# A change to a kernel

A Trainium2 kernel in raw Bass. Each change is traced through the code before it is run; then its result is given, and at the end why.

## The inputs

From the reference program:

~~~python
D_MODEL = 1024
BATCH = 1
SEQ = 256
DEPTH = 1
HG_HEADS = 4
HG_KDIM = 128
HG_VDIM = 128
HG_WIDTH = HG_HEADS * HG_KDIM
CHUNK = 32
LRU_WIDTH = 512
LRU_BLOCKS = 8
LRU_BLOCK_DIM = LRU_WIDTH // LRU_BLOCKS
CONV_WIDTH = 4
LRU_C = 8.0
D_MIX = HG_WIDTH + LRU_WIDTH
D_IN = 4 * HG_WIDTH + 2 * LRU_WIDTH
D_FF = -(-8 * D_MODEL // (3 * 256)) * 256
EPS = 1e-6
D_MIX_2 = D_MODEL
HEAD_DIM = 64
RET_WIDTH = D_MIX_2 // 2
SB_WIDTH = D_MIX_2 - RET_WIDTH
N_RET_HEADS = RET_WIDTH // HEAD_DIM
N_SB_HEADS = SB_WIDTH // HEAD_DIM
RET_CHUNK = 128
SB_BLOCK = 128
ROPE_BASE = 10000.0
IN_COLS = 4 * RET_WIDTH + 3 * SB_WIDTH
N_KEYS = 128
N_EXPERTS = N_KEYS * N_KEYS
PEER_HEADS = 8
PEER_TOPK = 16
PEER_QDIM = 256
PEER_HALF = PEER_QDIM // 2
PEER_BLOCK = 128
_drawn_inputs = setup_inputs
def setup_inputs(seed=0):
    out = dict(first_inputs(seed))
    for name, value in second_inputs(seed + 1).items():
        if name != "x":
            out[name + "_2"] = value
    return out
def setup_inputs(seed=0):
    import zlib
    import numpy as np
    out = dict(_drawn_inputs(seed))
    spreads = {}
    factors = {'hg_norm_w': 3.828,
     'lru_ba': 38.463,
     'lru_bx': 24.39,
     'sb_q_gain_2': 2.954,
     'sb_k_gain_2': 2.955,
     'ffn_norm_w': 3.146}
    for name, (base, spread) in spreads.items():
        noise = np.random.default_rng([zlib.crc32(name.encode()), seed]).standard_normal(out[name].shape)
        drawn = base * np.exp(spread * noise) if base else spread * noise
        out[name] = __import__('jax').numpy.asarray(drawn.astype(out[name].dtype))
    for name, factor in factors.items():
        out[name] = (out[name] * factor).astype(out[name].dtype)
    return out
~~~

## The kernel

This version passes the check below. Parts that the changes do not touch are left out, as marked.

~~~python
import math
from contextlib import ExitStack
import numpy as np
import concourse.bass as bass
from concourse import mybir
ALU = mybir.AluOpType
ACT = mybir.ActivationFunctionType
F32 = mybir.dt.float32
F32R = mybir.dt.float32r
U32 = mybir.dt.uint32
I32 = mybir.dt.int32
AX_X = mybir.AxisListType.X
T = 256
D = 1024
KD = D // 128
FF = 2816
NF = FF // 128
CH = 32
NCH = T // CH
LRU_C = 8.0
EPS = 1e-6
SLOTS = 16
WS = 6
NEXP = 16384
NEG = -3.0e38
VEC = {}
_at = 0
for _name, _n in (("mix", 8), ("ffn", 8), ("fin", 8), ("n1", 8), ("n2", 8), ("conv", 16), ("convb", 4), ("ba", 4),
                  ("bx", 4), ("la", 4), ("lb0", 4), ("lb1", 4), ("hgn", 1), ("retg", 4), ("sbq", 1), ("sbk", 1),
                  ("sbo", 1), ("adab", 48), ("c", 8)):
    VEC[_name] = (_at, _n)
    _at += _n
NVEC = _at
CST = {}
# ... lines 35 to 39 left out
NCST = _at
def shape_constants():
    c = np.zeros((128, NCST), np.float32)
    def put(name, a):
        s, n = CST[name]
        c[:, s:s + n] = np.asarray(a, np.float32).reshape(128, n)
# ... lines 46 to 59 left out
    put("iota", np.tile(np.arange(16), (128, 1)))
# ... lines 61 to 71 left out
    def __init__(self, sem):
        self.sem, self.n, self.items, self.past = sem, 0, [], {}
    def wait(self, *tickets):
        for sem, v in tickets:
            if self.past.get(sem.num, 0) < v:
                self.past[sem.num] = v
                self.items.append(lambda e, sem=sem, v=v: e.wait_ge(sem, v))
    def quiet(self, fn, *tickets):
        self.wait(*tickets)
        self.items.append(fn)
    def do(self, fn, *tickets):
        self.wait(*tickets)
        self.n += 1
        self.items.append(lambda e: fn(e).then_inc(self.sem, 1))
        return self.sem, self.n
    def run(self, eng):
        for f in self.items:
            f(eng)
def build(nc, xT, vecs, cst, decay, pos, w_in, w_out, w_gu, w_down, ada, w_in2, w_out2, w_q, w_iv, w_sv, w_rv, subk, lru_w,
          peer_down, peer_up, out):
    ctx = ExitStack()
    with ctx:
        def sb(name, n, dt=F32):
            return ctx.enter_context(nc.sbuf_tensor(name, [128, n], dt))
        def sem(name):
            return ctx.enter_context(nc.semaphore(name))
        with nc.sbuf_tensor("ring_lo", [128, SLOTS * 1024], F32R) as ring_lo, \
                nc.sbuf_tensor("skip0", [128, 2 * 1024], F32), \
                nc.sbuf_tensor("more_lo", [128, 12 * 1024], F32R) as more_lo, \
                nc.sbuf_tensor("ahi", [128, 4 * T], F32R) as ahi, nc.sbuf_tensor("alo", [128, 4 * T], F32R) as alo:
            pass
        ring_sb = sb("ring_sb", SLOTS * 1024)
        NBLK = 14
# ... lines 105 to 118 left out
        stdt = sb("stdt", 512)
        small = sb("small", 256)
        idsb = sb("idsb", 256, U32)
        tiu = sb("tiu", 32, U32)
        bcu = sb("bcu", 16, U32)
        abu = sb("abu", 32, U32)
        pb = [ctx.enter_context(nc.psum_tensor(f"pb{i}", [128, 512], F32)) for i in range(8)]
        def blk(i, n=1024):
            return arena[:, i * 1024:i * 1024 + n]
        def v3(ap, m):
            return ap.rearrange("p (n m) -> p n m", m=m)
        def half(ap, i):
            return ap[:, i * 512:(i + 1) * 512]
        def one_(ap, h):
            return ap[:, h * T:(h + 1) * T]
        def c_(name):
            s, n = CST[name]
            return cs[:, s:s + n]
        def vc(name, j=0, n=1):
            s = VEC[name][0] + j
            return vv[:, s:s + n]
        P = Queue(sem("s_pe"))
        V = Queue(sem("s_dve"))
        A = Queue(sem("s_act"))
        G = Queue(sem("s_pool"))
        SY = Queue(sem("s_sp"))
# ... lines 145 to 149 left out
        def act(o, i, f, *t, **kw):
            return A.do(lambda e: e.activation(o, i, f, **kw), *t)
        def tt(o, a, b, op, *t):
            return V.do(lambda e: e.tensor_tensor(o, a, b, op), *t)
        def ts(o, a, s1, op0, *t, s2=None, op1=None):
            if op1 is None:
                return V.do(lambda e: e.tensor_scalar(o, a, s1, None, op0), *t)
            return V.do(lambda e: e.tensor_scalar(o, a, s1, s2, op0, op1), *t)
        def stt(o, a, s, b, op0, op1, *t):
            return V.do(lambda e: e.scalar_tensor_tensor(out=o, in0=a, scalar=s, in1=b, op0=op0, op1=op1), *t)
        def vcopy(o, i, *t):
            return V.do(lambda e: e.tensor_copy(o, i), *t)
        def recip(o, i, *t):
            return V.do(lambda e: e.reciprocal(o, i), *t)
        def mm(o, l, r, start, stop, *t, sig=False, skip=False):
            fn = lambda e: e.matmul(o, l, r, start=start, stop=stop, skip_group_check=skip)
            return P.do(fn, *t) if sig else P.quiet(fn, *t)
        def table(name):
            A.quiet(lambda e: e.preload_act_table_set(name))
        MUL, ADD, SUB, MAX, MIN = ALU.mult, ALU.add, ALU.subtract, ALU.max, ALU.min
        LNEXP, SIGM = "natural_log_exp_and_others", "sigmoid_and_others"
        readers = [[] for _ in range(8)]
        turn = [0]
        ringset = [[0, 1, 2, 3]]
        def bank(i=None):
            if i is None:
                i = ringset[0][turn[0] % len(ringset[0])]
                turn[0] += 1
            P.wait(*readers[i])
            readers[i] = []
            return i
        units, freed, place, nth, before = [], {}, [], [], []
        last, cyc = {}, [0]
        def unit(src, where=None):
            if where is None:
                where = cyc[0] % SLOTS
                cyc[0] += 1
            u = len(units)
            units.append(src)
            place.append(where)
            before.append(last.get(where))
            nth.append(1 if before[u] is None else nth[before[u]] + 1)
            last[where] = u
            return u
        def slot(u):
            return ring_sb[:, place[u] * 1024:(place[u] + 1) * 1024]
        def landed(u):
            return s_slot[place[u]], 16 * nth[u]
        groups, ngroup, nsplit = [], [0], [0]
        wsp, wfree = {}, [[] for _ in range(WS)]
        def split_unit(u):
            s = nsplit[0] % WS
            hi, lo = whi[:, s * 1024:(s + 1) * 1024], ring_lo[:, place[u] * 1024:(place[u] + 1) * 1024]
            th = act(hi, slot(u), ACT.Copy, landed(u), *wfree[s])
            q = V if nsplit[0] % 4 == 3 or u in U_wq[4:] else G
            tl = q.do(lambda e: e.tensor_tensor(lo, slot(u), hi.bitcast(F32), SUB), landed(u), th)
            wsp[u] = (s, hi, lo, th, tl)
            nsplit[0] += 1
        def used(u, tk):
            wfree[wsp[u][0]] = [tk]
            freed[u] = [tk]
            held[0] -= 1
        held = [0]
        def ahead(first=None, n=None):
            first = ngroup[0] if first is None else first
            for g in range(first, len(groups) if n is None else first + n):
                new = [u for u in groups[g] if u not in wsp]
                if held[0] + len(new) > WS:
                    break
                for u in new:
                    split_unit(u)
                held[0] += len(new)
        def take(us):
            assert groups[ngroup[0]] == us
            ngroup[0] += 1
            ahead(ngroup[0] - 1)
        class Halves:
            def __init__(self, hi, lo):
                self.hi, self.lo, self.th, self.tl = hi, lo, {}, {}
        X = Halves(lambda k: one_(xhi, k), lambda k: one_(xlo, k))
        def split_x(k, src, t, h=X, slot_k=None, free=()):
            j = k if slot_k is None else slot_k
            h.th[k] = act(h.hi(j), src, ACT.Copy, t, *free)
            h.tl[k] = V.do(lambda e: e.tensor_tensor(h.lo(j), src, h.hi(j).bitcast(F32), SUB), h.th[k], t, *free)
        def products(o, u, c, ks, h, hk, start, stop, sig, skip=False):
            s, hi, lo, th, tl = wsp[u]
            P.wait(th)
            for i, k in enumerate(ks):
                mm(o, hi[:, c(k)], h.hi(hk(k)), start and i == 0, False, h.th[k], skip=skip)
                mm(o, hi[:, c(k)], h.lo(hk(k)), False, False, h.tl[k], skip=skip)
            for i, k in enumerate(ks):
                last = i == len(ks) - 1
                tk = mm(o, lo[:, c(k)], h.hi(hk(k)), False, stop and last, tl, sig=sig and last, skip=skip)
            return tk
        kc = lambda k: slice(k * 128, (k + 1) * 128)
        same = lambda k: k
        steps = []
        def hooks(n=1):
            for _ in range(n):
                if steps:
                    steps.pop(0)()
        def gemm(us, fresh=False, mid=None):
            take(us)
            b = bank()
            if fresh:
                for k in range(KD):
                    for i, u in enumerate(us):
                        tk = products(one_(pb[b], i), u, kc, [k], X, same, k == 0 and i == 0, k == KD - 1, True, skip=True)
                for u in us:
                    used(u, tk)
                return b, tk
            for i, u in enumerate(us):
                tk = products(one_(pb[b], i), u, kc, range(KD), X, same, True, True, True)
                used(u, tk)
                if i == 0:
                    (mid or hooks)()
            return b, tk
        def gemm_tok(us4):
            bs = [bank(), bank()]
            for p in range(2):
                us = us4[2 * p:2 * p + 2]
                take(us)
                if p:
                    hooks()
                for i, u in enumerate(us):
                    s, hi, lo, th, tl = wsp[u]
                    P.wait(th)
                    for kk in range(2):
                        k, cols = 4 * p + 2 * i + kk, slice(kk * 512, (kk + 1) * 512)
                        for tile in range(2):
                            o, tok = pb[bs[tile]][:, :], slice(tile * 128, (tile + 1) * 128)
                            mm(o, X.hi(k)[:, tok], hi[:, cols], k == 0, False, X.th[k])
                            mm(o, X.lo(k)[:, tok], hi[:, cols], False, False, X.tl[k])
                            tk = mm(o, X.hi(k)[:, tok], lo[:, cols], False, k == KD - 1, tl, sig=True)
                    used(u, tk)
            return bs, tk
        for i in range(4):
            SY.quiet(lambda e, i=i: e.dma_start(half(hT, i), half(xT, i)).then_inc(s_x[i], 16))
        A.quiet(lambda e: e.dma_start(cs[:, :], cst).then_inc(s_ld[0], 16))
        A.quiet(lambda e: e.dma_start(vv[:, :], vecs).then_inc(s_ld[3], 16))
        posi = xn[:, 1024:1024 + T].bitcast(I32)
        A.quiet(lambda e: e.dma_start(posi, pos.to_broadcast([128, T])).then_inc(s_ld[2], 16))
        L_cst, L_pos, L_vec = (s_ld[0], 16), (s_ld[2], 16), (s_ld[3], 16)
        def pairs(us):
            for i in range(0, len(us), 2):
                groups.append(us[i:i + 2])
            return us
        U_f = pairs([unit(w_in[4 + i]) for i in range(4)])
        U_qq = pairs([unit(w_in[i]) for i in range(4)])
        U_lx = pairs([unit(w_in[16 + i]) for i in range(4)])
        U_lw = unit(lru_w)
        U_i = pairs([unit(w_iv[i]) for i in range(4)])
        U_lg = pairs([unit(w_in[20 + i]) for i in range(4)])
        U_g = pairs([unit(w_in[12 + i]) for i in range(4)])
        U_wo = pairs([unit(w_out[i]) for i in range(8)])
        U_gate, U_up, U_ada, U_dn, ada_at = [], [], [], [], []
        for j in range(NF + 2):
            if j < NF:
                U_gate.append(unit(w_gu[j]))
                U_up.append(unit(w_gu[NF + j]))
                groups.append([U_gate[j], U_up[j]])
            n = len(U_ada)
            for _ in range(min(48 - n, 3)):
                k, c = len(U_ada) // 6, len(U_ada) % 6
                U_ada.append(unit(ada[k * 128:(k + 1) * 128, c * 1024:(c + 1) * 1024]))
            ada_at.append(range(n, len(U_ada)))
            if j >= 2:
                U_dn.append(unit(w_down[j - 2]))
                if j < NF:
                    groups.append([U_dn[j - 2]])
        groups.append(U_dn[NF - 2:])
        U_sq = pairs([unit(w_in2[16 + i]) for i in range(4)])
        U_sk = pairs([unit(w_in2[20 + i]) for i in range(4)])
        U_sv = pairs([unit(w_sv[i]) for i in range(4)])
        U_rq = pairs([unit(w_in2[i]) for i in range(4)])
        U_rk = pairs([unit(w_in2[4 + i]) for i in range(4)])
        U_rv = pairs([unit(w_rv[i]) for i in range(4)])
        U_dec = [unit(decay[:, 0:1024]), unit(decay[:, 1024:2048])]
        U_rg = pairs([unit(w_in2[12 + i]) for i in range(4)])
        U_wo2 = pairs([unit(w_out2[i]) for i in range(8)])
        U_wq = pairs([unit(w_q[i], (cyc[0] + i % 8) % SLOTS) for i in range(16)])
        hk = lambda k: one_(hT, k)
        xk = lambda k: one_(xn, k)
        class Squares:
            def __init__(self, cols2=None):
                self.cols2, self.late, self.prev = cols2, None, {}
            def feed(self, k, t, free=()):
                s = 0 if k == 0 else 2 + (k - 1) % 6
                o = one_(sq, s)
                ta = act(o, hk(k), ACT.Square, t, *free, *self.prev.get(s, []))
                self.settle()
                self.late = (k, s, o, ta, free)
            def settle(self):
                if self.late is None:
                    return
                k, s, o, ta, free = self.late
                a1, a2 = one_(sq, 0), one_(sq, 1)
                self.late = None
                if k == KD - 1:
                    self.end = [ta]
                    if self.cols2 is not None:
                        self.end.append(ts(one_(sq, s + 1), o, self.cols2(k), MUL, ta, *self.prev[s + 1]))
                    return
                self.t = ta if k == 0 else tt(a1, a1, o, ADD, ta, self.t)
                if self.cols2 is not None:
                    if k == 0:
                        self.t = self.t2 = ts(a2, o, self.cols2(k), MUL, ta, *free)
                    else:
                        self.t2 = stt(a2, o, self.cols2(k), a2, MUL, ADD, ta, self.t2)
                self.prev[s] = [self.t] + ([self.t2] if self.cols2 is not None else [])
            def total(self):
                self.settle()
                self.b = bank()
                n = T if self.cols2 is None else 2 * T
                t = [self.t] if self.cols2 is None else [self.t, self.t2]
                mm(pb[self.b][:, 0:n], c_("ones"), sq[:, 0:n], True, False, *t)
                self.t = mm(pb[self.b][:, 0:n], c_("ones"), sq[:, 2 * T:2 * T + n], False, True, *self.end, sig=True)
            def rstd(self, free=()):
                self.total()
                t = act(stdt[:, 0:T], pb[self.b][:, 0:T], ACT.Ln, self.t, *free, scale=1.0 / D, bias=c_("eps"))
                readers[self.b] = [t]
                return t
        def inv_root(o, i, *t):
            return act(o, i, ACT.Exp, *t, scale=-0.5)
        def normed(squares, scale, shift, dst, t, t_free, h=X, full=False):
            def low(k, th):
                if shift is None:
                    return V.do(lambda e: e.tensor_tensor(h.lo(k), dst(k), h.hi(k).bitcast(F32), SUB), th, *t_free)
                return stt(h.lo(k), dst(k), shift(k), h.hi(k).bitcast(F32), ADD, SUB, th, *t_free)
            for k in range(KD):
                tk = stt(dst(k), hk(k), scale(k), t[0], MUL, MUL, t[1], *t_free)
                if shift is None:
                    h.th[k] = act(h.hi(k), dst(k), ACT.Copy, tk, *t_free)
                else:
# ... lines 384 to 398 left out
        t_pos = vcopy(cosT[:, :], posi, L_pos)
        normed(s0, lambda k: vc("mix", k), None, xk, (one_(rstd, 0), t_r0), (t_pos,))
        fin2 = small[:, 128:136]
        t_fin2 = tt(fin2, vc("fin", 0, 8), vc("fin", 0, 8), MUL)
        lbm, e0, e1, lbd, oml = (small[:, 4 * i:4 * i + 4] for i in range(5))
        sp, su, sp_acc, nsp = (small[:, 20 + 8 * i:24 + 8 * i] for i in range(4))
        cs8 = small[:, 52:60]
        w2_ = small[:, 60:64]
        t = tt(lbm, vc("lb0", 0, 4), vc("lb1", 0, 4), MAX)
        ta = tt(e0, vc("lb0", 0, 4), lbm, SUB, t)
        tb = tt(e1, vc("lb1", 0, 4), lbm, SUB, t)
        t_ = ts(sp, vc("la", 0, 4), -1.0, MUL)
        t_ = tt(su, vc("la", 0, 4), sp, MAX, t_)
        ta = act(e0, e0, ACT.Exp, ta)
        tb = act(e1, e1, ACT.Exp, tb)
# ... lines 414 to 418 left out
        def softplus_table():
# ... lines 420 to 428 left out
            t = ts(sp, sp, 0.0, MAX, t)
            t = stt(sp, sp_acc, 2.0, sp, MUL, ADD, t)
            return ts(nsp, sp, -LRU_C, MUL, t)
        def rope_tables():
            ang, kk_, rr_ = cosT[:, :], one_(stdt, 0), one_(stdt, 1)
            MAGIC = 12582912.0
            t = ts(ang, ang, c_("invf"), MUL, t_pos, t_r0)
            t = ts(kk_, ang, 1.0 / (2 * math.pi), MUL, t, s2=MAGIC, op1=ADD)
            t = ts(kk_, kk_, -MAGIC, ADD, t)
            c1 = 6.28125
            c2 = float(np.float32(round((2 * math.pi - c1) * 2 ** 21) / 2 ** 21))
            c3 = 2 * math.pi - c1 - c2
            for cc in (c1, c2, c3):
                t = stt(ang, kk_, -cc, ang, MUL, ADD, t)
            PI_ = 3.1415925
            t = ts(ang, ang, PI_, MIN, t, s2=-PI_, op1=MAX)
            t1 = act(sinT[:, :], ang, ACT.Sin, t)
            t2 = act(rr_, ang, ACT.Sin, t, scale=0.5)
            t = tt(rr_, rr_, rr_, MUL, t2)
            return [t1, ts(cosT[:, :], rr_, -2.0, MUL, t, t1, s2=1.0, op1=ADD)]
        sf, ff, kk, lf, bb, eb, kdec, qs, qdec, vtok, kstT, scT = (blk(i) for i in range(12))
        Sst = arena[:, 12 * 1024:14 * 1024]
        lx, xc, lg, gs = xn[:, 0:1024], xn[:, 1024:2048], bb, qs
        t_X = [*X.th.values(), *X.tl.values()]
        table(SIGM)
        t_z = V.do(lambda e: e.memset(scT, 0.0))
# ... lines 455 to 465 left out
        for i in range(2):
# ... lines 467 to 471 left out
            if i == 0:
                t_cs = act(cs8, vc("c", 0, 8), ACT.Sigmoid)
                t_c = tt(cs8, cs8, vc("c", 0, 8), MUL, t_cs)
        table(LNEXP)
        t_lf = act(lf, ff, ACT.Ln, *t_f)
# ... lines 477 to 488 left out
        for i in range(2):
# ... lines 490 to 492 left out
            for j in (2 * i, 2 * i + 1):
                tj = ts(one_(xc, j), one_(lx, j), vc("conv", 12 + j), MUL, t, *t_X, s2=vc("convb", j), op1=ADD)
                for tap in (2, 1, 0):
                    s = 3 - tap
                    tj = stt(xc[:, j * T + s:(j + 1) * T], lx[:, j * T:(j + 1) * T - s], vc("conv", tap * 4 + j),
                             xc[:, j * T + s:(j + 1) * T], MUL, ADD, tj)
                t_xc.append(tj)
# ... lines 500 to 511 left out
        for tile in range(2):
            b = bank(6 + tile)
            for h in range(4):
                s = slice(h * T + tile * 128, h * T + tile * 128 + 128)
                tk = mm(pb[b][:, h * 128:(h + 1) * 128], kdec[:, s], qdec[:, s], True, True, t_kd, t_qd, sig=True)
            t = V.do(lambda e, o=v3(half(scT, tile), 128), i=v3(pb[b][:, :], 128): e.copy_predicated(o, hgm, i), tk, t_z)
            readers[b] = [t]
# ... lines 519 to 525 left out
        for hp in range(2):
            b = bank(6 + hp)
            for hh in range(2):
                h = 2 * hp + hh
                for tile in range(2):
                    mm(pb[b][:, hh * T + tile * 128:hh * T + tile * 128 + 128],
                       vtok[:, tile * 512 + h * 128:tile * 512 + h * 128 + 128],
                       scT[:, tile * 512 + h * 128:tile * 512 + h * 128 + 128], hh == 0 and tile == 0, False,
                       t_sc[tile], t_v[tile], skip=True)
        t_S, t_in = [None] * NCH, [None] * NCH
        NS = 4
        def Sof(c):
            return Sst[:, (c % NS) * 512:(c % NS + 1) * 512]
        def state_step(c):
            b = bank(4 + c % 2)
            tile, r = c // 4, 32 * (c % 4)
            for h in range(4):
                tk = mm(pb[b][:, h * 128:(h + 1) * 128], kstT[r:r + 32, tile * 512 + h * 128:tile * 512 + h * 128 + 128],
                        vtok[r:r + 32, tile * 512 + h * 128:tile * 512 + h * 128 + 128], True, True,
                        t_kT[tile], t_v[tile], sig=h == 3)
            fr = [t_in[c + 1 - NS]] if c + 1 - NS >= 1 else []
            if c == 0:
                t = vcopy(Sof(1), pb[b][:, :], tk)
            else:
                for h in range(4):
                    hs = slice(h * 128, (h + 1) * 128)
                    t = stt(Sof(c + 1)[:, hs], Sof(c)[:, hs], eb[:, h * T + c * CH + CH - 1:h * T + c * CH + CH],
                            pb[b][:, hs], MUL, ADD, tk, t_S[c], t_eb, *fr)
            readers[b] = [t]
            t_S[c + 1] = t
        def inter_step(c):
            if c == 0:
                return
            for h in range(4):
                tk = mm(pb[6 + h // 2][:, (h % 2) * T + c * CH:(h % 2) * T + (c + 1) * CH],
                        Sof(c)[:, h * 128:(h + 1) * 128], qdec[:, h * T + c * CH:h * T + (c + 1) * CH],
                        False, c == NCH - 1, t_S[c], sig=h == 3, skip=True)
            t_in[c] = tk
        def lru_gates():
            t_r, t_ig = [], []
            for gi, (dst, bias, lst) in enumerate(((ff, "ba", t_r), (lf, "bx", t_ig))):
                for i in range(2):
                    b = bank()
                    for jj in range(2):
                        j = 2 * i + jj
                        tk = mm(one_(pb[b], jj), slot(U_lw)[:, (gi * 4 + j) * 128:(gi * 4 + j + 1) * 128],
                                one_(xc, j), True, True, landed(U_lw), t_xc[j], sig=True)
                    for jj in range(2):
                        j = 2 * i + jj
                        t = act(one_(dst, j), one_(pb[b], jj), ACT.Sigmoid, tk, t_k, t_lf, t_b, bias=vc(bias, j))
                        lst.append(t)
                    readers[b] = [t]
# ... lines 578 to 588 left out
        for i in range(2):
# ... lines 590 to 596 left out
            t = act(g_, g_, ACT.Tanh, t, scale=math.sqrt(2.0 / math.pi))
            t = stt(g_, g_, 1.0, x_, ADD, MUL, t)
            t_lg.append(ts(g_, g_, 0.5, MUL, t))
            inter_step(2 * i + 1)
# ... lines 601 to 603 left out
        t = tt(la_, a_, a_, MUL, t_a, t_th)
        t = stt(la_, la_, 1.0, th_, ADD, MUL, t)
        t = act(la_, la_, ACT.Sqrt, t)
        t_bi = tt(la_, la_, ig_, MUL, t, t_i)
# ... lines 608 to 622 left out
        M = Halves(X.hi, X.lo)
# ... lines 624 to 629 left out
        def hg_norm():
            for hp in range(2):
                b = bank(4 + hp)
                tk = mm(pb[b][:, :], c_("ones"), half(sq, hp), True, True, tq[hp], sig=True)
                t = act(half(stdt, 0), pb[b][:, :], ACT.Ln, tk, *tm[-1:], scale=1.0 / 128, bias=c_("eps"))
                readers[b] = [t]
                t = inv_root(half(rstd, 0), half(stdt, 0), t, *tm[-1:])
                t = stt(half(eb, hp), pb[6 + hp][:, :], vc("hgn"), half(rstd, 0), MUL, MUL, t, t_in[NCH - 1], tq[hp], *t_S[1:])
                readers[6 + hp] = [t]
                tm.append(t)
                t = tt(half(eb, hp), half(eb, hp), half(gs, hp), MUL, t, t_gs[hp])
                for k in (2 * hp, 2 * hp + 1):
                    split_x(k, one_(eb, k), t, M, free=(t_win,))
        def residual(us, h, first, squares, between, gate=None, free=()):
            rest = [k for k in range(KD) if k not in first]
            us = [us[2 * i:2 * i + 2] for i in range(4)]
            bs = []
            for i in range(3):
                take(us[i])
                bs.append(bank())
                for j, u in enumerate(us[i]):
                    products(one_(pb[bs[i]], j), u, kc, first, h, same, j == 0, False, False, skip=True)
                if i == 0:
                    between()
            for i in range(4):
                if i == 3:
                    take(us[3])
                    bs.append(bank())
                    for j, u in enumerate(us[3]):
                        products(one_(pb[bs[3]], j), u, kc, first, h, same, j == 0, False, False, skip=True)
                for j, u in enumerate(us[i]):
                    tk = products(one_(pb[bs[i]], j), u, kc, rest, h, same, False, True, True, skip=True)
                    used(u, tk)
                for j in range(2):
                    k = 2 * i + j
                    if gate is None:
                        tv = tt(hk(k), hk(k), one_(pb[bs[i]], j), ADD, tk)
                    else:
                        tv = stt(hk(k), one_(pb[bs[i]], j), gate(k), hk(k), MUL, ADD, tk)
                    squares.feed(k, tv, free)
                readers[bs[i]] = [tv]
                if i < 2:
                    ahead()
            return tk
        X.th, X.tl = {}, {}
        s1 = Squares()
        tp = residual(U_wo, M, [4, 5, 6, 7], s1, hg_norm, free=tm)
        t = s1.rstd()
        t = inv_root(one_(rstd, 0), one_(stdt, 0), t)
        normed(s1, lambda k: vc("ffn", k), None, xk, (one_(rstd, 0), t), (tp, t_y), h=X)
        accm, acch, accl = arena[:, 2 * 1024:8 * 1024], more_lo[:, 6 * 1024:], more_lo[:, 0:6 * 1024]
        sgm = [arena[:, i * T:(i + 1) * T] for i in range(4)]
        atk = Halves(lambda j: one_(ahi, j), lambda j: one_(alo, j))
        table(SIGM)
        t_rope = rope_tables()
        table(SIGM)
        ringset[0] = [0, 1, 2]
        for b in range(4, 8):
            bank(b)
        t_dn = [None] * NF
        def ada_part(n):
            k, c = n // 6, n % 6
            o, u = accm[:, c * 1024:(c + 1) * 1024], U_ada[n]
            if k == 0:
                t = ts(o, slot(u), cs8[:, 0:1], MUL, landed(u), t_c, *tm)
            else:
                t = stt(o, slot(u), cs8[:, k:k + 1], o, MUL, ADD, landed(u), t_ac[c])
            freed[u] = [t]
            t_ac[c] = t
            if k == KD - 1:
                ada_late.append(c)
        def ada_split():
            if ada_late:
                c = ada_late.pop(0)
                o, hi, lo = (a[:, c * 1024:(c + 1) * 1024] for a in (accm, acch, accl))
                t = act(hi, o, ACT.Copy, t_ac[c])
                t_ac[c] = V.do(lambda e: e.tensor_tensor(lo, o, hi.bitcast(F32), SUB), t)
        ada_late = []
        t_ac = {}
        s2 = Squares(lambda k: fin2[:, k:k + 1])
        for j in range(NF + 2):
            if j < NF:
                b, tk = gemm([U_gate[j], U_up[j]], j == 0)
                s = sgm[j % 4]
                fr = [atk.th[j - 4], atk.tl[j - 4]] if j >= 4 else []
                t = act(s, one_(pb[b], 0), ACT.Sigmoid, tk, *fr, *t_ac.values() if j < 4 else ())
                t = tt(s, one_(pb[b], 0), s, MUL, t)
                t = tt(s, s, one_(pb[b], 1), MUL, t)
                readers[b] = [t]
                split_x(j, s, t, atk, slot_k=j % 4, free=[t_dn[j - 4]] if j >= 4 else [])
            ada_split()
            for n in ada_at[j]:
                ada_part(n)
            if 2 <= j < NF:
                k = j - 2
                take([U_dn[k]])
                for n in range(8):
                    tk = products(one_(pb[4 + n // 2], n % 2), U_dn[k], lambda _, n=n: kc(n), [k], atk, lambda k: k % 4,
                                  k == 0 and n % 2 == 0, False, n == 7, skip=True)
                used(U_dn[k], tk)
                t_dn[k] = tk
        t_ffn = t
        mod = small[:, 64:112]
        def ada_sums(c0, c1):
            b = bank()
            for n in range(c0, c1):
                for part in (acch, accl):
                    tk = mm(pb[b][:, 2 * n:2 * n + 2], part[:, n * 128:(n + 1) * 128], one_r[:, :], part is acch, part is accl,
                            *t_ac.values(), sig=n == c1 - 1 and part is accl)
            def take_sums():
                both = pb[b][:, 0:96].rearrange("p (n c) -> p n c", c=2)[:, :, 0]
                readers[b] = [tt(mod[:, c0:c1], both[:, c0:c1], vc("adab", c0, c1 - c0), ADD, tk)]
                return readers[b][0]
            return take_sums
        ringset[0] = [0, 1, 2, 3]
        t_mod = ada_sums(0, 24)()
        g1s, g2s = small[:, 112:120], small[:, 120:128]
        t1 = stt(g1s, mod[:, 8:16], 1.0, vc("n1", 0, 8), ADD, MUL, t_mod)
        t1 = tt(g1s, g1s, vc("fin", 0, 8), MUL, t1)
        t_mods = [t1, t_mod]
        table(LNEXP)
        take(U_dn[NF - 2:])
        for i in range(4):
            for n in (2 * i, 2 * i + 1):
                for k in (NF - 2, NF - 1):
                    tk = products(one_(pb[4 + i], n % 2), U_dn[k], lambda _, n=n: kc(n), [k], atk, lambda k: k % 4,
                                  False, k == NF - 1, True, skip=True)
            for n in (2 * i, 2 * i + 1):
                tv = tt(hk(n), hk(n), one_(pb[4 + i], n % 2), ADD, tk)
                s2.feed(n, tv, (t_fin2,))
            readers[4 + i] = [tv]
        for u in U_dn[NF - 2:]:
            used(u, tk)
        ringset[0] = [0, 1, 2, 3]
        t_gu = tk
        sub = [subk_sb[:, 0:1024], subk_sb[:, 1024:2048]]
        for i in range(2):
            A.quiet(lambda e, i=i: e.dma_start(sub[i], subk[:, i * 1024:(i + 1) * 1024]).then_inc(s_ld[4], 16), tk)
        L_sub = s_ld[4], 32
        r1, r2 = one_(rstd, 0), one_(rstd, 1)
        s2.total()
        s12 = pb[s2.b]
        t1 = vcopy(one_(stdt, 0), s12[:, 0:T], s2.t)
        t = stt(one_(stdt, 1), one_(stdt, 0), EPS, s12[:, T:2 * T], MUL, ADD, t1)
        readers[s2.b] = [t]
        t = act(one_(stdt, 1), one_(stdt, 1), ACT.Ln, t, scale=1.0 / D, bias=c_("eps2"))
        t_rr = inv_root(r2, one_(stdt, 1), t)
        t1 = act(one_(stdt, 0), one_(stdt, 0), ACT.Ln, t1, t, scale=1.0 / D, bias=c_("eps"))
        t_r1 = inv_root(r1, one_(stdt, 0), t1)
        late_sums = ada_sums(24, 48)
        normed(s2, lambda k: g1s[:, k:k + 1], lambda k: mod[:, k:k + 1], xk, (r2, t_rr), (*t_mods, t_gu, s2.t))
        t_X = [*X.th.values(), *X.tl.values()]
        t_x1 = [stt(hk(k), hk(k), vc("fin", k), r1, MUL, MUL, t_r1, *t_X) for k in range(KD)]
        t_mod2 = late_sums()
        t_g2s = stt(g2s, mod[:, 32:40], 1.0, vc("n2", 0, 8), ADD, MUL, t_mod2)
        rq2, rk2, sbq, sbk, rv, sv, rgs = (blk(i) for i in range(7))
        scR = [arena[:, 7 * 1024 + i * 384:7 * 1024 + (i + 1) * 384] for i in range(4)]
        w9 = 9 * 1024 - 512
        az, be, st = ([arena[:, w9 + (3 * a + i) * 384:w9 + (3 * a + i + 1) * 384] for i in range(3)] for a in range(3))
        raw, tmp, yr, ys = sq[:, 0:1024], sq[:, 1024:2048], xn[:, 0:1024], xn[:, 1024:2048]
        cb = cosT[:, :].unsqueeze(1).broadcast_to([128, 2, T])
        sb_ = sinT[:, :].unsqueeze(1).broadcast_to([128, 2, T])
        t_tmp = {0: s2.t, 1: s2.t}
        t_raw = {0: s2.t, 1: s2.t}
        def rope(us, dst):
            done = []
            def turn(i, t):
                b2 = bank()
                tk = mm(pb[b2][:, :], c_("rot"), half(raw, i), True, True, t, sig=True)
                ta = tt(v3(half(dst, i), T), v3(half(raw, i), T), cb, MUL, t, *t_rope, *t_ac.values())
                t = tt(v3(half(raw, i), T), v3(pb[b2][:, :], T), sb_, MUL, tk, ta)
                readers[b2] = [t]
                t_raw[i] = tt(half(dst, i), half(dst, i), half(raw, i), ADD, t)
                done.append(t_raw[i])
            for i in range(2):
                b, tk = gemm(us[2 * i:2 * i + 2])
                t = act(half(raw, i), pb[b][:, :], ACT.Copy, tk, t_raw[i])
                readers[b] = [t]
                hooks()
                steps.insert(0, lambda i=i, t=t: turn(i, t))
            return done
        def group_rms(src, gain, i, dst, *t):
            tq = act(half(tmp, i), src, ACT.Square, t_tmp[i], *t)
            b = bank()
            tk = mm(pb[b][:, :], c_("bd64"), half(tmp, i), True, True, tq, sig=True)
            ta = act(half(tmp, i), pb[b][:, :], ACT.Ln, tk, bias=c_("eps"))
            readers[b] = [ta]
            tr = inv_root(half(tmp, i), half(tmp, i), ta)
            t_tmp[i] = stt(dst, src, gain, half(tmp, i), MUL, MUL, tr)
            return t_tmp[i]
        def head_scores(kT, qT, h, t):
            r, j = 64 * (h % 2), h // 2
            b = bank()
            mm(pb[b][:, 0:T], kT[r:r + 64, j * T:j * T + 128], qT[r:r + 64, j * T:(j + 1) * T], True, True, *t)
            tk = mm(pb[b][:, T:T + 128], kT[r:r + 64, j * T + 128:(j + 1) * T], qT[r:r + 64, j * T + 128:(j + 1) * T],
                    True, True, sig=True)
            return b, tk
        def head_out(w, v, h, b, t):
            r, o = 64 * (h % 2), (h // 2 % 2) * T
            mm(pb[b][r:r + 64, o:o + T], v[:, h * 64:(h + 1) * 64], w[:, 0:T], True, False, *t, skip=True)
            return mm(pb[b][r:r + 64, o + 128:o + T], v[:, 512 + h * 64:512 + (h + 1) * 64], w[:, T:T + 128],
                      False, True, sig=True, skip=True)
        def normed_heads(us, dst, gain):
            done = []
            for i in range(2):
                b, tk = gemm(us[2 * i:2 * i + 2], us is U_sq and i == 0)
                t = act(half(dst, i), pb[b][:, :], ACT.Copy, tk, *t_ac.values())
                readers[b] = [t]
                steps.append(lambda i=i, t=t: done.append(group_rms(half(dst, i), gain, i, half(dst, i), t)))
            return done
        def token_major(us, dst):
            done = []
            bs, tk = gemm_tok(us)
            for tile in range(2):
                t = act(half(dst, tile), pb[bs[tile]][:, :], ACT.Copy, tk, *t_ac.values())
                readers[bs[tile]] = [t]
                done.append(t)
            return done
        t_sq = normed_heads(U_sq, sbq, vc("sbq"))
        t_sk = normed_heads(U_sk, sbk, vc("sbk"))
        t_sv = token_major(U_sv, sv)
        sbm = c_("sbm").unsqueeze(1).broadcast_to([128, 2, 128])
        def diag(ap):
            return bass.AP(ap.tensor, ap.offset, [ap.ap[0], [256, 2], [1, 128]])
        t_be, t_st, t_w, t_ys, t_cum = {}, {}, {}, {}, {}
        def sb_logits(h):
            n = h % 3
            b, tk = head_scores(sbk, sbq, h, [*t_sq, *t_sk])
            t_abs = act(az[n], pb[b][:, 0:384], ACT.Abs, tk, *([t_ys[h - 3]] if h >= 3 else [s2.t]), scale=0.125)
            t = act(az[n], az[n], ACT.Exp, t_abs, scale=-1.0)
            t = act(az[n], az[n], ACT.Ln, t, bias=c_("one"))
            tb = ts(be[n], pb[b][:, 0:384], 0.125, MUL, t_abs, *([t_w[h - 3]] if h >= 3 else []), s2=0.0, op1=MIN)
            tb = tt(be[n], be[n], az[n], SUB, tb, t)
            t = stt(st[n], pb[b][:, 0:384], -0.125, be[n], MUL, ADD, tb, *([t_cum[h - 3]] if h >= 3 else []))
            readers[b] = [t]
            t_be[h] = tb
            t_st[h] = tt(diag(st[n]), diag(st[n]), sbm, MUL, t)
        def sb_weights(h):
            n = h % 3
            b = bank()
            mm(pb[b][:, 0:384], c_("tri"), st[n], True, False, t_st[h], skip=True)
            tk = mm(pb[b][:, 128:256], c_("ones"), st[n][:, 256:384], False, True, sig=True, skip=True)
            t_cum[h] = tk
            t = tt(be[n], be[n], pb[b][:, 0:384], ADD, tk, t_be[h])
            readers[b] = [t]
            t = act(az[n], be[n], ACT.Exp, t)
            t_w[h] = tt(diag(az[n]), diag(az[n]), sbm, MUL, t)
        def sb_out(h):
            if h % 4 == 0:
                bank(6 + h // 4)
            t_ys[h] = head_out(az[h % 3], sv, h, 6 + h // 4, [t_w[h], *t_sv])
        def sb_step(i):
            if i < 8:
                sb_logits(i)
            if 1 <= i <= 8:
                sb_weights(i - 1)
            if 2 <= i:
                sb_out(i - 2)
        M = Halves(X.hi, X.lo)
        t_sbn = {}
        def sb_norm(i):
            t = act(half(ys, i), pb[6 + i][:, :], ACT.Copy, t_ys[4 * i + 3], *t_X)
            readers[6 + i] = [t]
            t_sbn[i] = group_rms(half(ys, i), vc("sbo"), i, half(ys, i), t)
        steps += [lambda i=i: sb_step(i) for i in range(10)]
        steps += [lambda i=i: sb_norm(i) for i in range(2)]
# ... lines 896 to 903 left out
        def ret_scores(h):
            b, tk = head_scores(rk2, rq2, h, [*t_rq, *t_rk])
            dec = slot(U_dec[h // 4])[:, (h % 4) * T:(h % 4 + 1) * T]
            w = scR[h % 4]
            fr = [t_yr[h - 4]] if h >= 4 else []
            tt(w[:, 0:T], pb[b][:, 0:T], dec, MUL, tk, landed(U_dec[h // 4]), *fr)
            t = tt(w[:, T:T + 128], pb[b][:, T:T + 128], dec[:, 0:128], MUL)
            readers[b] = [t]
            t_scR[h] = t
            freed[U_dec[h // 4]] = [t]
        def ret_out(h):
            if h % 4 == 0:
                bank(4 + h // 4)
            t_yr[h] = head_out(scR[h % 4], rv, h, 4 + h // 4, [t_scR[h], *t_rv])
        t_rg = []
        t_yc = {}
        def ret_mean(i):
            t = act(half(yr, i), pb[4 + i][:, :], ACT.Copy, t_yr[4 * i + 3], *t_X)
            readers[4 + i] = [t]
            b = bank()
            tk = mm(pb[b][:, :], c_("bd64"), half(yr, i), True, True, t, sig=True)
            t = tt(half(yr, i), half(yr, i), pb[b][:, :], SUB, tk)
            readers[b] = [t]
            t_yc[i] = t
        def ret_norm(i):
            tq = act(half(tmp, i), half(yr, i), ACT.Square, t_yc[i], t_tmp[i])
            b = bank()
            tk = mm(pb[b][:, :], c_("bd64"), half(tmp, i), True, True, tq, sig=True)
            ta = act(half(tmp, i), pb[b][:, :], ACT.Ln, tk, bias=c_("eps"))
            readers[b] = [ta]
            t_tmp[i] = inv_root(half(tmp, i), half(tmp, i), ta)
# ... lines 935 to 938 left out
        b, tk = gemm(U_rg[0:2])
        t_rg0 = act(half(rgs, 0), pb[b][:, :], ACT.Copy, tk, *t_ac.values())
        readers[b] = [t_rg0]
        for h in range(4, 8):
# ... lines 943 to 949 left out
        def ret_norms():
            for i in range(2):
                ret_norm(i)
                for k in (2 * i, 2 * i + 1):
                    t_yc[i] = stt(one_(yr, k), one_(yr, k), vc("retg", k), one_(tmp, k), MUL, MUL, t_tmp[i])
            table(SIGM)
            t = act(half(raw, 0), half(rgs, 0), ACT.Sigmoid, t_rg0, t_raw[0])
            t_rg.append(tt(half(rgs, 0), half(rgs, 0), half(raw, 0), MUL, t))
# ... lines 958 to 962 left out
        t = act(half(raw, 1), pb[b][:, :], ACT.Sigmoid, tk, t_raw[1])
        t = tt(half(rgs, 1), pb[b][:, :], half(raw, 1), MUL, t, *t_ac.values())
        readers[b] = [t]
        t_rg.append(t)
        table(LNEXP)
        def gated():
            late = None
            for k in range(4):
                t = tt(one_(yr, k), one_(yr, k), one_(rgs, k), MUL, t_yc[k // 2], t_rg[k // 2])
                M.th[k] = act(M.hi(k), one_(yr, k), ACT.Copy, t, t_win2)
                if late is not None:
                    low(late, t)
                late = k
            low(late, t)
        def low(k, t):
            M.tl[k] = V.do(lambda e: e.tensor_tensor(M.lo(k), one_(yr, k), M.hi(k).bitcast(F32), SUB), M.th[k], t, t_win2)
        s3 = Squares()
        tp = residual(U_wo2, M, [4, 5, 6, 7], s3, gated, gate=lambda k: mod[:, 16 + k:17 + k],
                      free=(*t_x1, *t_tmp.values(), *t_rg))
        t = s3.rstd()
        t = inv_root(one_(rstd, 0), one_(stdt, 0), t)
        X = Halves(X.hi, X.lo)
        t_h2 = normed(s3, lambda k: g2s[:, k:k + 1], lambda k: mod[:, 24 + k:25 + k], xk, (one_(rstd, 0), t),
                      (tp, *M.tl.values(), *M.th.values(), t_g2s), h=X, full=True)
        t_X = [*t_h2]
        SC = [blk(0, 2048), blk(2, 2048)]
# ... lines 989 to 1002 left out
        def query(h, mid):
            b, tk = gemm(U_wq[2 * h:2 * h + 2], h == 0, mid)
            t = act(qry[h % 2], pb[b][:, :], ACT.Copy, tk, s3.t, *([t_sco[h - 2]] if h >= 2 else []))
            readers[b] = [t]
            t_qry[h] = t
        t_qry = {}
        def scores(h):
            b = bank()
            for tile in range(2):
                for p in range(2):
                    c = (2 * h + p) % 8
                    tk = mm(pb[b][:, (2 * tile + p) * 128:(2 * tile + p + 1) * 128],
                            qry[h % 2][:, p * T + tile * 128:p * T + tile * 128 + 128], sub[h // 4][:, c * 128:(c + 1) * 128],
                            True, True, t_qry[h], L_sub, sig=True)
            t_sco[h] = tk
            for tile in range(2):
# ... lines 1019 to 1021 left out
        def turned(src, dst, tile, t0, free=()):
            lst = []
            for g in range(2):
                b = bank()
                for n in range(4):
                    fn = lambda e, o=pb[b][:, n * 128:(n + 1) * 128], \
                        i=src(4 * g + n)[:, tile * 128:(tile + 1) * 128]: e.transpose(o, i, c_("ident"))
                    tk = P.do(fn, *t0)
                t = act(dst[:, g * 512:(g + 1) * 512], pb[b][:, :], ACT.Copy, tk, *free)
                readers[b] = [t]
                lst.append(t)
            return lst
        def gate_rows():
            lst = []
            for g in range(2):
                b = bank()
                for n in range(4):
                    k = 4 * g + n
                    t = ts(dg[:, k * 128:(k + 1) * 128], c_("ident"), mod[:, 40 + k:41 + k], MUL, s3.t)
                    tk = mm(pb[b][:, n * 128:(n + 1) * 128], c_("ones"), dg[:, k * 128:(k + 1) * 128], True, True, t,
                            sig=True)
                t = act(g2b[:, g * 512:(g + 1) * 512], pb[b][:, :], ACT.Copy, tk, t_sco[7])
                readers[b] = [t]
                lst.append(t)
            return lst
        def top16(src, tmp_, vals, idx, *t):
            t1 = V.do(lambda e: e.max(vals[:, 0:8], src), *t)
            V.do(lambda e: e.max_index(idx[:, 0:8], vals[:, 0:8], src), t1)
            t1 = V.do(lambda e: e.match_replace(tmp_, vals[:, 0:8], src, NEG), t1)
            t1 = V.do(lambda e: e.max(vals[:, 8:16], tmp_), t1)
            return V.do(lambda e: e.max_index(idx[:, 8:16], vals[:, 8:16], tmp_), t1)
        t_ids, t_gt = {}, {}
        def choose(n):
# ... lines 1055 to 1073 left out
            t = V.do(lambda e: e.tensor_reduce(iab, v3(eq, 16), AX_X, ADD), t)
            t_ids[n] = stt(idsb[:, n * 16:(n + 1) * 16], iab[:, 0:16], 128.0, iab[:, 16:32], MUL, ADD, t)
            tr = recip(ssum, ssum, te)
            t = ts(gts[:, n * 16:(n + 1) * 16], exn, ssum, MUL, tr)
# ... lines 1078 to 1081 left out
        fifo = [(p, freed[last[p]]) for p in others] + [(SLOTS + i, t_X) for i in range(3)]
        row_uses = [0] * len(rows_at)
        def gather(table_, col, tk_ids):
            s, free = fifo.pop(0)
            o = rows_at[s]
            row_uses[s] += 1
            G.quiet(lambda e: e.indirect_dma_start(
                o, None, table_, bass.IndirectOffsetOnAxis(ap=idsb[:, col:col + 1], axis=0)).then_inc(s_row[s], 16),
                tk_ids, *free)
            return s, o, (s_row[s], 16 * row_uses[s])
        R = 4
        NB = 256 // R
        BPC = 16 // R
        downs = {}
        t_mmu = {}
        def down_rows(i):
            downs[i] = [gather(peer_down, i * R + j, t_ids[i // BPC]) for j in range(R)]
        def down_dots(i):
            tile = i // (NB // 2)
            for j in range(R):
                s, o, tl = downs[i][j]
                col = i * R + j
                t = V.do(lambda e, o=o, col=col, tile=tile: e.tensor_tensor_reduce(
                    o, o, h2t[tile], 1.0, 0.0, MUL, ADD, aa[:, col:col + 1]), tl, *t_h2t[tile])
                fifo.append((s, [t]))
            return act(ae[:, i * R:i * R + R], aa[:, i * R:i * R + R], ACT.Gelu, t)
        def weights_of(i, te):
            cols = slice(i * R, i * R + R)
            t = tt(ae[:, cols], ae[:, cols], gts[:, cols], MUL, te, t_gt[i // BPC][1])
            return [act(dgr[col % 16], c_("ident"), ACT.Copy, t, *([t_mmu[col - 16]] if col >= 16 else []),
                        scale=ae[:, col:col + 1]) for col in range(i * R, i * R + R)]
        ups = {}
        def prepare(i):
            if i + 1 < NB and i + 1 not in downs:
                down_rows(i + 1)
            te = down_dots(i)
            if i % BPC == 1 and i // BPC + 2 < 16:
                choose(i // BPC + 2)
            t_dg = weights_of(i, te)
            ups[i] = [(*gather(peer_up, i * R + j, t_ids[i // BPC]), t_dg[j]) for j in range(R)]
        def add_rows(i):
            tile = i // (NB // 2)
            for j in range(R):
# ... lines 1125 to 1130 left out
                mm(pb[4 + 2 * tile][:, :], dgr[col % 16], o[:, 0:512], first, end, tl, t_d)
                tk = mm(pb[5 + 2 * tile][:, :], dgr[col % 16], o[:, 512:1024], first, end, sig=True)
                t_mmu[col] = tk
                fifo.append((s, [tk]))
            return tk
        def finish(tile, tk):
            for g in range(2):
                gsl = slice(g * 512, (g + 1) * 512)
                t = tt(dg[:, 0:512], pb[4 + 2 * tile + g][:, :], g2b[:, gsl], MUL, tk, *t_g2, (V.sem, V.n))
                t = tt(x2t[:, gsl], x2t[:, gsl], dg[:, 0:512], ADD, t, *t_x2t)
            A.quiet(lambda e: e.dma_start(out[tile * 128:(tile + 1) * 128, :], x2t).then_inc(s_out, 16), t)
# ... lines 1142 to 1167 left out
        for u, src in enumerate(units):
            SY.quiet(lambda e, u=u, src=src: e.dma_start(slot(u), src).then_inc(s_slot[place[u]], 16),
                     *(freed[before[u]] if before[u] is not None else []))
        SY.wait((s_out, 32))
        block = ctx.enter_context(nc.Block())
        @block.sync
        def _(e):
            SY.run(e)
        @block.gpsimd
        def _(e):
            G.run(e)
        @block.scalar
        def _(e):
            A.run(e)
        @block.vector
        def _(e):
            V.run(e)
        @block.tensor
        def _(e):
            P.run(e)
def kernel(**inputs):
# ... lines 1189 to 1193 left out
    def fm(v):
        return v.reshape(-1, 128).T
    def units(w):
        n = w.shape[1] // 128
        return _np.ascontiguousarray(w.reshape(8, 128, n, 128).transpose(2, 1, 0, 3)).reshape(n, 128, 1024)
    def rows(w):
        return _np.ascontiguousarray(w.reshape(4, 2, 128, 512).transpose(0, 2, 1, 3)).reshape(4, 128, 1024)
    def twice(v):
        return _np.concatenate([v.reshape(-1), v.reshape(-1)]).reshape(128, 1)
# ... lines 1203 to 1228 left out
    for name, v in arrays.items():
        v = _np.ascontiguousarray(v)
        feed[f"in_{name}"] = v
        args.append(nc.dram_tensor(f"in_{name}", v.shape, _mybir.dt.from_np(v.dtype), kind="ExternalInput").ap())
    o = nc.dram_tensor("out_0", (256, 1024), _mybir.dt.float32, kind="ExternalOutput").ap()
# ... lines 1234 to 1237 left out
~~~

## The check

Each version is built for the chip and then run in the instruction-level simulator with its race detector on. The run must end, and the outputs must be finite and agree with the reference within bounds. A version can fail by a data race, a semaphore race, a deadlock, NaN or inf, wrong values, a read of memory that it has not written, or a refusal by the build. The simulator fills memory that was never written with NaN and refuses most reads of bytes that still belong to an earlier tile.

## Change 1, to the kernel above

~~~diff
--- before.py
+++ after.py
@@ -302,6 +302,8 @@
         U_lg = pairs([unit(w_in[20 + i]) for i in range(4)])
         U_g = pairs([unit(w_in[12 + i]) for i in range(4)])
         U_wo = pairs([unit(w_out[i]) for i in range(8)])
+        def ada_kc(n):
+            return n % 24 // 3, n // 24 * 3 + n % 3
         U_gate, U_up, U_ada, U_dn, ada_at = [], [], [], [], []
         for j in range(NF + 2):
             if j < NF:
@@ -309,8 +311,8 @@
                 U_up.append(unit(w_gu[NF + j]))
                 groups.append([U_gate[j], U_up[j]])
             n = len(U_ada)
-            for _ in range(min(48 - n, 3)):
-                k, c = len(U_ada) // 6, len(U_ada) % 6
+            for _ in range(min(48 - n, 2 + (j < 2))):
+                k, c = ada_kc(len(U_ada))
                 U_ada.append(unit(ada[k * 128:(k + 1) * 128, c * 1024:(c + 1) * 1024]))
             ada_at.append(range(n, len(U_ada)))
             if j >= 2:
@@ -688,7 +690,7 @@
             bank(b)
         t_dn = [None] * NF
         def ada_part(n):
-            k, c = n // 6, n % 6
+            k, c = ada_kc(n)
             o, u = accm[:, c * 1024:(c + 1) * 1024], U_ada[n]
             if k == 0:
                 t = ts(o, slot(u), cs8[:, 0:1], MUL, landed(u), t_c, *tm)
@@ -728,6 +730,8 @@
                                   k == 0 and n % 2 == 0, False, n == 7, skip=True)
                 used(U_dn[k], tk)
                 t_dn[k] = tk
+        while ada_late:
+            ada_split()
         t_ffn = t
         mod = small[:, 64:112]
         def ada_sums(c0, c1):
@@ -735,18 +739,12 @@
             for n in range(c0, c1):
                 for part in (acch, accl):
                     tk = mm(pb[b][:, 2 * n:2 * n + 2], part[:, n * 128:(n + 1) * 128], one_r[:, :], part is acch, part is accl,
-                            *t_ac.values(), sig=n == c1 - 1 and part is accl)
+                            *(t_ac[n // 8] for n in range(c0, c1)), sig=n == c1 - 1 and part is accl)
             def take_sums():
                 both = pb[b][:, 0:96].rearrange("p (n c) -> p n c", c=2)[:, :, 0]
                 readers[b] = [tt(mod[:, c0:c1], both[:, c0:c1], vc("adab", c0, c1 - c0), ADD, tk)]
                 return readers[b][0]
             return take_sums
-        ringset[0] = [0, 1, 2, 3]
-        t_mod = ada_sums(0, 24)()
-        g1s, g2s = small[:, 112:120], small[:, 120:128]
-        t1 = stt(g1s, mod[:, 8:16], 1.0, vc("n1", 0, 8), ADD, MUL, t_mod)
-        t1 = tt(g1s, g1s, vc("fin", 0, 8), MUL, t1)
-        t_mods = [t1, t_mod]
         table(LNEXP)
         take(U_dn[NF - 2:])
         for i in range(4):
@@ -767,6 +765,11 @@
             A.quiet(lambda e, i=i: e.dma_start(sub[i], subk[:, i * 1024:(i + 1) * 1024]).then_inc(s_ld[4], 16), tk)
         L_sub = s_ld[4], 32
         r1, r2 = one_(rstd, 0), one_(rstd, 1)
+        t_mod = ada_sums(0, 24)()
+        g1s, g2s = small[:, 112:120], small[:, 120:128]
+        t1 = stt(g1s, mod[:, 8:16], 1.0, vc("n1", 0, 8), ADD, MUL, t_mod)
+        t1 = tt(g1s, g1s, vc("fin", 0, 8), MUL, t1)
+        t_mods = [t1, t_mod]
         s2.total()
         s12 = pb[s2.b]
         t1 = vcopy(one_(stdt, 0), s12[:, 0:T], s2.t)
~~~

### Trace

1. The hunks, in order.
 - Hunk 1 adds `ada_kc(n)`, returning `n % 24 // 3, n // 24 * 3 + n % 3`.
 - Hunk 2 sets the ada units per trip to `2 + (j < 2)` and takes `k, c` from `ada_kc`. It touches the unit list, ring slots, `s_slot` and `ada_at`.
 - Hunk 3 uses the same map in `ada_part`, over `accm` columns `c*1024`.
 - Hunk 4 adds `while ada_late: ada_split()`, touching `accm`, `acch` and `accl`.
 - Hunk 5 narrows the waits of `ada_sums` to `t_ac[n // 8]`. It also removes one `ringset` line and the first `ada_sums(0, 24)` block.
 - Hunk 6 puts that block back just before `s2.total()`. It touches a ring bank, `mod` and `g1s`.

2. Is the map a bijection? n=0,1,2 give k=0 with c=0,1,2. n=3 gives (1,0), n=23 gives (7,2), n=24 gives (0,3), n=47 gives (7,5). All 48 pairs appear once. For each c, k rises from 0 to 7, so the `k == 0` write comes first and `t_ac[c]` exists for every `stt`. The source slice and `ada_part` use the same map, and `k` is taken from `len(U_ada)` before the append. This closes.

3. Are all 48 units made? j=0 and j=1 make 3 each, total 6. After trip j the total is 6+2(j-1): 24 at j=10, 46 at j=21, 48 at j=22. At j=23 `min(48 - n, 2)` is 0 and the range is empty. `ada_at` still has 24 entries for the loop of NF+2=24 trips. This closes.

4. When are the columns split? n=21 (c=0, k=7) falls at j=9, and n=22,23 at j=10. `ada_split` runs before `ada_part`, so c=0,1,2 split at j=10,11,12. n=45 falls at j=21 and n=46,47 at j=22. c=3 splits at j=22, c=4 at j=23, and c=5 remains. The new `while` takes c=5 before any sum is emitted. The `t` inside `ada_split` is local, so `t_ffn = t` keeps its value.

5. Can the earlier split of c=0..2 overwrite live data? The layout lines are partly left out. If the arena follows `ring_sb`, then `more_lo` lies on arena columns 2K to 14K: `accl` on `accm`, and `acch` on blocks 8 to 13. Those blocks held `qdec`, `vtok`, `kstT`, `scT` and the states. The ACT copy waits `t_ac[c]`, whose chain began with `*tm`. The `tm` instructions waited `t_in[NCH - 1]` and `*t_S[1:]`. The Trainium skill's TensorE page says matmuls complete in program order, so the earlier PE reads of these blocks are done. The low half is written after the ACT copy through `t`. No data of c=3..5 shares those columns, as each c has its own 1024. This closes.

6. Does a later first write of c=3..5 meet another tenant of arena 5K to 8K? They now begin at j=11 with `t_c` and `*tm`, in the same V queue after ten trips. The loop's other arena user, `sgm`, holds columns 0 to 1023. `act(s, ..., *t_ac.values() if j < 4 ...)` at j=1 still follows three ada steps of j=0, so the V counts it waits for remain. This closes.

7. Can the new unit order deadlock SP against the splits? In a steady trip the units are gate, up, two ada, down: 5, where the old form had up to 6. Let gate j be position p. At `take([U_gate[j], U_up[j]])` with WS=6, `ahead` reaches at most the down unit of the next trip, p+9. Its load requires positions up to p-7 freed, which is an ada unit of trip j-2, already emitted on V. At the down `take` the reach is p+11, needing p-5, gate j-1, already consumed. At the end, j=21: d19 is p+4, a46 and a47 are p+5 and p+6, d20 and d21 are p+7 and p+8. d21 needs p-8, an ada unit of j=19. The next pair, at p+9 and p+10, needs p-6, the down unit of j=19. Every required free precedes its waiter in emission. At the start j=0 and j=1 have 5 units each, as before. No cycle appears.

8. Do slot semaphores stay sound? Each load waits `freed[before[u]]`, and an ada unit is freed by its V ticket, itself after `landed(u)`. One DMA per slot is in flight, so `16 * nth[u]` counts only its own and earlier loads. The total of cyclic units is still the same, so the placement of later units is unchanged.

9. Are the narrowed waits enough? Column block n of `acch` and `accl` covers n*128, so its 1024-column group is n // 8: n=0..23 gives c=0..2, and n=24..47 gives c=3..5. The first call waits `t_ac[0..2]`, the V low writes, which themselves followed the ACT high copies. The second call waits c=3..5. Both halves are ordered before their reads. The 24 repeated tickets collapse in `past`.

10. Who else leaned on the full wait? Later writers of the arena, such as `normed_heads` and `rope`, either name `*t_ac.values()` or follow a gemm ticket. Both `ada_sums` calls are still emitted on PE before the U_sq gemm, and PE completes in order, so their reads end before `sbq` or `az` overwrite those columns.

11. Banks. With the first `ringset[0] = [0, 1, 2, 3]` gone, [0, 1, 2] holds through the last down products. Those use `pb[4 + i]`, and `take` calls no `bank`. The retained line restores four banks before the moved block. The order of `bank()` calls stays first sums, `s2.total`, second sums, so `turn` gives the same banks, and `P.wait(*readers[i])` guards each. Inside a bank, each n issues its start matmul and then its accumulating one consecutively. Clearing bits leaves data intact, so finished columns survive.

12. Does the move form a V and PE cycle? V's read of the sums now sits after the eight `s2.feed` calls and waits PE's `ada_sums`. PE there waits only older `t_ac`. `s2.total` settles V work after that read, and its matmuls come after it on PE. No cycle. Names: `t1` is overwritten by `vcopy` only after `t_mods` holds it; `tk` inside `ada_sums` is local, so `t_gu` is intact; `g1s` is defined before `normed` uses it.

13. Parts of `normed` and the layout are left out, but no deciding step changed there. The riskiest access is the PE read of `acch` and `accl` under narrowed waits, closed by `*(t_ac[n // 8] for n in range(c0, c1))` together with the `while ada_late` drain. Each c is still summed over k in the same order, so values should be unchanged. The forecast is a pass.

Verdict before the run: it passes the check (chance of passing: 93 in 100).

### Result

The version passed the check.

## Why change 1 passed

A near version read memory that it had not written, or went out of bounds:

~~~text
RuntimeError: Attempt to read data for sbuf tensor more_lo (id: 8) accessed memory that's potentially conflicting with
  - arena (line 95, 
~~~

From that version to this one:

~~~diff
--- before.py
+++ after.py
@@ -731,4 +731,6 @@
                 used(U_dn[k], tk)
                 t_dn[k] = tk
+        while ada_late:
+            ada_split()
         t_ffn = t
         mod = small[:, 64:112]
@@ -744,10 +746,4 @@
                 return readers[b][0]
             return take_sums
-        ringset[0] = [0, 1, 2, 3]
-        t_mod = ada_sums(0, 24)()
-        g1s, g2s = small[:, 112:120], small[:, 120:128]
-        t1 = stt(g1s, mod[:, 8:16], 1.0, vc("n1", 0, 8), ADD, MUL, t_mod)
-        t1 = tt(g1s, g1s, vc("fin", 0, 8), MUL, t1)
-        t_mods = [t1, t_mod]
         table(LNEXP)
         take(U_dn[NF - 2:])
@@ -770,4 +766,9 @@
         L_sub = s_ld[4], 32
         r1, r2 = one_(rstd, 0), one_(rstd, 1)
+        t_mod = ada_sums(0, 24)()
+        g1s, g2s = small[:, 112:120], small[:, 120:128]
+        t1 = stt(g1s, mod[:, 8:16], 1.0, vc("n1", 0, 8), ADD, MUL, t_mod)
+        t1 = tt(g1s, g1s, vc("fin", 0, 8), MUL, t1)
+        t_mods = [t1, t_mod]
         s2.total()
         s12 = pb[s2.b]
~~~

The change lets the last ada columns finish almost at the end of the loop, and each trip splits only one. By `ada_kc` with two units a trip, n=45 (c=3) comes at j=21 and n=46, 47 (c=4, 5) at j=22. As `ada_split()` runs before `ada_part`, c=3 is split at j=22 and c=4 at j=23, the last trip. Column c=5 is left in `ada_late`. The new `while ada_late:` splits it before any sum. In the kernel before, n=47 came at j=15, and the trips to j=20 emptied the list.

The near version lacks that drain, and `ada_sums(24, 48)` reads c=5 of `acch` and `accl` from n=40 on, never written under `more_lo`. Its message fits: a read of `more_lo` whose bytes belong to `arena`. The pair is likely `acch` first, as `for part in (acch, accl)` has it. The rule is from the message and the check: in the simulator, for most reads, the bytes must have been last written under the tensor that reads them.

The near version also has the first sums earlier; their c=0..2 were split by j=12, so the move does not explain the message (a move without the drain was not run). Each `ada_sums` call's waits name just the columns it reads.

On a chip. No chip run of this version is shown, and a pass in the simulator leaves that open.

The trace in hindsight. The forecast was right. Step 4 decided it: c=3 split at j=22, c=4 at j=23, "c=5 remains", then the drain; the recount agrees. Step 6's "after ten trips" is one short, as eleven (j=0 to j=10) come before j=11; nothing rests on it. Step 5 rested on left-out allocation lines ("If the arena follows `ring_sb`"); the near version's message supports that `more_lo` and `arena` share bytes. Step 7's distances recount: p+9 needs p-7, p+11 needs p-5, d21 at p+8 needs p-8. The pass settles, in the simulator, the slot order of step 7 and the narrowed waits of step 9. Step 13 named the narrowed waits together with the drain as riskiest; the near run singles out the drain.

To carry over. When a change reorders or slows the work that feeds a list emptied one item per trip, count the items left after the last trip and find what empties them before the first read of their results.
